# A change to a kernel

A Trainium2 kernel in raw Bass. Each change is traced through the code before it is run; then its result is given, and at the end why.

## The inputs

From the reference program:

~~~python
D_MODEL = 1024
BATCH = 1
SEQ = 256
DEPTH = 1
GRID_W = 64
CTX_LEN = 256
N_MIXERS = 2
N_HEADS = 16
HEAD_DIM = D_MODEL // N_HEADS
NA_MAX_ROWS = 8
NA_COLS = 16
POOL_SIZES = (2, 4, 8, 16)
N_POOL_GROUPS = len(POOL_SIZES)
POOL_GROUP_DIM = D_MODEL // N_POOL_GROUPS
N_EXPERTS = 32
TOP_K = 4
D_EXPERT = D_MODEL
SWIGLU_LIMIT = 7.0
SWIGLU_ALPHA = 1.702
RMS_EPS = 1e-6
N_ATTN_LAYERS = (DEPTH + N_MIXERS - 1) // N_MIXERS
N_POOL_LAYERS = DEPTH // N_MIXERS
kernel_name = 'hybrid_natten_pool_moe_dit'
_drawn_inputs = setup_inputs
def setup_inputs(seed: int = 0) -> dict:
    key = jax.random.key(seed)
    ks = jax.random.split(key, 20)
    f32 = jnp.float32
    D = D_MODEL
    nrm = lambda k, shape, s: jax.random.normal(k, shape, f32) * s
    return {
        'x': nrm(ks[0], (BATCH, SEQ, D), 1.0),
        'c': nrm(ks[1], (BATCH, D), 1.0),
        'ctx': nrm(ks[2], (BATCH, CTX_LEN, D), 1.0),
        'c_ctx': nrm(ks[3], (D,), 1.0),
        'ada_w': nrm(ks[4], (DEPTH, D, 6 * D), 0.5 * D ** -0.5),
        'ada_b': nrm(ks[5], (DEPTH, 6 * D), 0.02),
        'norm_g': 1.0 + nrm(ks[6], (DEPTH, 4, D), 0.05),
        'na_w_qkv': nrm(ks[7], (N_ATTN_LAYERS, D, 3 * D), D ** -0.5),
        'na_w_o': nrm(ks[8], (N_ATTN_LAYERS, D, D), D ** -0.5),
        'na_rpb': nrm(ks[9], (N_ATTN_LAYERS, N_HEADS, 2 * NA_MAX_ROWS - 1, 2 * NA_COLS - 1), 0.1),
        'pool_w': nrm(ks[10], (N_POOL_LAYERS, N_POOL_GROUPS, POOL_GROUP_DIM, POOL_GROUP_DIM), POOL_GROUP_DIM ** -0.5),
        'pool_b': nrm(ks[11], (N_POOL_LAYERS, N_POOL_GROUPS, POOL_GROUP_DIM), 0.02),
        'pool_scale': 1.0 + nrm(ks[12], (N_POOL_LAYERS, D), 0.1),
        'moe_w_router': nrm(ks[13], (DEPTH, D, N_EXPERTS), D ** -0.5),
        'moe_b_router': nrm(ks[14], (DEPTH, N_EXPERTS), 0.01),
        'moe_w_up': nrm(ks[15], (DEPTH, N_EXPERTS, D, 2 * D_EXPERT), D ** -0.5),
        'moe_b_up': nrm(ks[16], (DEPTH, N_EXPERTS, 2 * D_EXPERT), 0.02),
        'moe_w_down': nrm(ks[17], (DEPTH, N_EXPERTS, D_EXPERT, D), D_EXPERT ** -0.5),
        'moe_b_down': nrm(ks[18], (DEPTH, N_EXPERTS, D), 0.02),
    }
def setup_inputs(seed=0):
    import zlib
    import numpy as np
    out = dict(_drawn_inputs(seed))
    spreads = {}
    factors = {'na_rpb': 4.332, 'moe_b_up': 8.0, 'moe_b_down': 8.0, 'moe_b_router': 2.778}
    for name, (base, spread) in spreads.items():
        noise = np.random.default_rng([zlib.crc32(name.encode()), seed]).standard_normal(out[name].shape)
        drawn = base * np.exp(spread * noise) if base else spread * noise
        out[name] = __import__('jax').numpy.asarray(drawn.astype(out[name].dtype))
    for name, factor in factors.items():
        out[name] = (out[name] * factor).astype(out[name].dtype)
    return out
~~~

## The kernel

This version passes the check below. Parts that the changes do not touch are left out, as marked.

~~~python
from contextlib import ExitStack
import concourse.bass as bass
import numpy as np
from concourse import mybir
from concourse.alu_op_type import AluOpType as ALU
F32 = mybir.dt.float32
F32R = mybir.dt.float32r
BF16 = mybir.dt.bfloat16
I32 = mybir.dt.int32
ACT = mybir.ActivationFunctionType
AX = mybir.AxisListType
P = 128
D = 1024
TOK = 256
CTX = 256
KC = D // P
HEADS, HD = 16, 64
GRID_W, ROWS, WIN = 64, 4, 16
RPB_ROWS, RPB_COLS = 15, 31
E, TOPK = 32, 4
SLOTS = 64
TWICE = (6, 14, 22)
HALVES = (2, 4, 9, 11, 17, 19, 26, 28)
HALF_SLOTS = SLOTS // 2
SMALL_SHARE = TOK * TOPK * len(HALVES) // (E - 2)
MAX_EXTRA = SMALL_SHARE // (HALF_SLOTS + 1) + (TOK * TOPK - SMALL_SHARE) // (SLOTS + 1) + 1
SECOND = E - 1
FIXED_PLACES = E - 1
PLACE_OF = [p for p in range(FIXED_PLACES) for _ in range(2 if p in TWICE else 1)] + [FIXED_PLACES]
FIXED = len(PLACE_OF) - 1
NCOL = FIXED + 1 + MAX_EXTRA + 1
EPS = 1e-6
NEG = -1.0e30
NOT_A_LOGIT = -3.0e38
LIMIT, ALPHA = 7.0, 1.702
HALF = 512
RING = 12
ADA0, QK, VV, ADA1, ADA2, WO, EXP = 0, 8, 16, 20, 28, 36, 40
PER, UPS = 6, 4
BUFS = 9
BIAS_SLOTS, BIAS_ROWS = 10, 6
def build(nc, x, c, ctx_in, c_ctx, ada_w, ada_b, norm_g, w_qkv, w_o, rpb, w_router, b_router,
          w_up, b_up, w_down, b_down, out):
    with ExitStack() as st:
        def sb(name, shape, dt=F32):
            return st.enter_context(nc.sbuf_tensor(name, shape, dt))
        def also(name, shape):
            with nc.sbuf_tensor(name, shape, F32R) as tensor:
                return tensor
        def sem(name):
            return st.enter_context(nc.semaphore(name))
        pair = [st.enter_context(nc.psum_tensor(f"pair{i}", [P, 2, HALF], F32)) for i in range(4)]
        bank = [pair[i // 2][:, i % 2, :] for i in range(8)]
        ring_low = also("ring_low", [P, RING, 2048])
# ... lines 55 to 65 left out
        acc = hT_mem[:, 2048:4096].rearrange("p (t d) -> p t d", t=2)
# ... lines 67 to 81 left out
        y_high, y_low = v_round[:, 3072:3584], hT_low_mem[:, 512:1024]
# ... lines 83 to 89 left out
        tmp = v_mem[:, 0:2048].rearrange("p (t d) -> p t d", t=2)
        junk = v_mem[:, 2048:3072]
# ... lines 92 to 97 left out
        gate1, shift2, scale2, gate2 = mod
# ... lines 99 to 114 left out
        ident = sb("ident", [P, P])
        ones = sb("ones", [P, P])
        before = sb("before", [P, P])
# ... lines 118 to 154 left out
        gate_slot = sb("gate_slot", [P, 1])
        zeros = sb("zeros", [1, P + HALF], BF16)
        rank_col = sb("rank_col", [P, 2, NCOL])
        gate_col = sb("gate_col", [P, 2, NCOL])
        block_no = sb("block_no", [E, NCOL])
        whose_i = sb("whose_i", [1, NCOL], I32)
        total_i = sb("total_i", [1, 1], I32)
        turn = sb("turn", [E, NCOL])
        turn_rank = sb("turn_rank", [E, NCOL])
        middle, last_one, number = sb("middle", [E, 1]), sb("last_one", [E, 1]), sb("number", [E, 1])
        slot_in = [sem(f"slot_in{i}") for i in range(RING)]
        expert_in = [sem(f"expert_in{j}") for j in range(PER)]
        ring_free = sem("ring_free")
        split_step, x_split, ctx_high, ctx_split = sem("split_step"), sem("x_split"), sem("ctx_high"), sem("ctx_split")
        w_split, split_used = sem("w_split"), sem("split_used")
        in_g0, gcol_ready, cols_ready = sem("in_g0"), sem("gcol_ready"), sem("cols_ready")
        rowsT_done, mod_dve, mod_act = sem("rowsT_done"), sem("mod_dve"), sem("mod_act")
        in_c, in_adab, in_x, in_ctx = sem("in_c"), sem("in_adab"), sem("in_x"), sem("in_ctx")
        in_router, in_gain, in_res = sem("in_router"), sem("in_gain"), sem("in_res")
        in_bdown, in_bup, out_done = sem("in_bdown"), sem("in_bup"), sem("out_done")
        in_bias = [sem(f"in_bias{i}") for i in range(BIAS_SLOTS)]
        pool_step = sem("pool_step")
        consts = sem("consts")
        dve_step = sem("dve_step")
        adab_zero = sem("adab_zero")
# ... lines 180 to 199 left out
        tables_ready, rank_ready, bsel_ready, bup_split = sem("tables_ready"), sem("rank_ready"), sem("bsel_ready"), sem("bup_split")
# ... lines 201 to 209 left out
        part_done, acc_done = sem("part_done"), sem("acc_done")
        gated, fin_ready = sem("gated"), sem("fin_ready")
        def chunk_here(eng, n):
            eng.wait_ge(slot_in[n % RING], 16 * (n // RING + 1))
        def expert_chunk_here(eng, p, j):
            eng.wait_ge(expert_in[j], p * 16 + 16)
        def slot_of(n):
            return (n + 8) % RING
        def tiles(b):
            rows = HALF_SLOTS if isinstance(b, int) and b < FIXED and PLACE_OF[b] in HALVES else SLOTS
            return P // rows, rows, D * rows // P
        def expert_chunk(p, j):
            i = (PER * p + j) % BUFS
            if i == 0:
                return kT_mem[:, :]
            if i == 1:
                return tokens[:, :, :].rearrange("p a d -> p (a d)")
            if i == 8:
                return late[:, :]
            return ring[:, 2 * i - 4:2 * i - 2, :].rearrange("p s n -> p (s n)")
        def proj_here(eng, i):
            if i % 8 == 7:
                eng.wait_ge(split_used, i + 1)
            else:
                eng.wait_ge(proj_done, i + 1 - i // 8)
        def step_columns(s):
            what, k = s // KC, s % KC
            if what < 2:
                return slot_of(QK + k), slice(D * what, D * what + D)
            return slot_of(VV + k // 2), slice(D * (k % 2), D * (k % 2) + D)
        def token_rows(src):
            return src[0].rearrange("(t p) d -> p t d", p=P)
        def by_row(t):
            return t.rearrange("p (r c) -> p r c", c=GRID_W)
        def backwards(t):
            return by_row(t)[:, :, ::-1]
        def wchunk(n):
            return ring[:, slot_of(n), :]
        def wpair(n, i):
            return ring[:, slot_of(n + i // 2), D * (i % 2):D * (i % 2) + D]
        def load_bias(eng, h):
            s = h % BIAS_SLOTS
            for half in range(2):
                first = (h * RPB_ROWS + 5 - half) * RPB_COLS + 15 - (GRID_W - 1)
                src = bass.AP(rpb.tensor, first, [[1, GRID_W], [RPB_COLS, BIAS_ROWS], [1, GRID_W]])
                dst = bias[64 * half:64 * half + 64, s, :]
                eng.dma_start(dst.rearrange("p (i c) -> p i c", i=BIAS_ROWS), src).then_inc(in_bias[s], 16)
        def number_of_blocks(eng):
            eng.wait_ge(tables_ready, 1)
            return eng.value_load(total_i[0:1, 0:1], min_val=FIXED + 1, max_val=FIXED + 1 + MAX_EXTRA)
        LAST_BANKS = ((6, 7), (0, 1))
        TR_BANK = [2 + i % 6 for i in range(8)]
        BC1 = [(0, 0), (0, 1), (0, 2), (0, 3)]
        DUOS = HEADS
        MASK_AT = [5 + i for i in range(HEADS - BIAS_SLOTS)]
        BC_AT = [1, 3, 5, 7]
        ADA2_AT = 10
        block = st.enter_context(nc.Block())
        @block.sync
        def _(sp):
            ada_k = ada_w[0].rearrange("(k p) n -> k p n", p=P)
            qkv_k = w_qkv[0].rearrange("(k p) n -> k p n", p=P)
            v_2k = w_qkv[0].rearrange("(j k p) n -> j p k n", p=P, k=2)
            wo_2k = w_o[0].rearrange("(j k p) n -> j p k n", p=P, k=2)
            def source(n):
                if n < QK:
                    return ada_k[n - ADA0, :, 0:2048]
                if n < VV:
                    return qkv_k[n - QK, :, 0:2048]
                if n < ADA1:
                    return v_2k[n - VV, :, :, 2048:3072]
                if n < ADA2:
                    return ada_k[n - ADA1, :, 2048:4096]
                if n < WO:
                    return ada_k[n - ADA2, :, 4096:6144]
                return wo_2k[n - WO, :, :, :]
            def load(n):
                if n >= RING:
                    sp.wait_ge(ring_free, n - RING + 1)
                src = source(n)
                dst = wchunk(n)
                if len(src.shape) == 3:
                    dst = dst.rearrange("p (k n) -> p k n", k=2)
                sp.dma_start(dst, src).then_inc(slot_in[n % RING], 16)
            sp.dma_start(tokens[:, 0:2, :], token_rows(x)).then_inc(in_x, 16)
            for n in range(4):
                load(n)
            sp.dma_start(tokens[:, 2:4, :], token_rows(ctx_in)).then_inc(in_ctx, 16)
            for n in range(4, ADA1):
                load(n)
            sp.wait_ge(tr_done, 8)
            for h in range(BIAS_SLOTS):
                load_bias(sp, h)
            for n in range(ADA1, WO):
                load(n)
            for h in range(BIAS_SLOTS, HEADS):
                sp.wait_ge(bias_used, 2 * ((h - BIAS_SLOTS) // 2 + 1))
                load_bias(sp, h)
            for n in range(WO, EXP):
# ... lines 309 to 311 left out
            def load_chunk(e, j, p):
                src = (up_2k[bass.ds(e, 1), j] if j < UPS else down_4k[bass.ds(e, 1), j - UPS])
                sp.dma_start(expert_chunk(p, j), src.rearrange("a p n -> (a p) n")).then_inc(expert_in[j], 16)
            def load_expert(e, p, chunks=range(PER)):
                for j in chunks:
                    sp.wait_ge(ring_free, EXP + PER * p + j - BUFS + 1)
                    sp.wait_ge(expert_in[j], 16 * p)
                    load_chunk(e, j, p)
            sp.wait_ge(ring_free, ADA2 + 1)
            sp.dma_start(bup, b_up[0]).then_inc(in_bup, 16)
            for j in range(3, PER):
                sp.wait_ge(ring_free, ADA2 + 2 * (j - 2) + 2)
                load_chunk(0, j, 0)
            sp.wait_ge(s_done, DUOS)
            load_chunk(0, 0, 0)
            sp.wait_ge(bias_used, DUOS)
            load_chunk(0, 1, 0)
            sp.wait_ge(bup_split, 1)
            load_chunk(0, 2, 0)
            for j in range(2):
                sp.wait_ge(ring_free, WO + 2 * j + 2)
                sp.wait_ge(expert_in[j], 16)
                load_chunk(SECOND, j, 1)
            sp.wait_ge(h2_ready, 2)
            load_expert(SECOND, 1, range(2, PER))
            sp.wait_ge(tables_ready, 1)
            for p in range(2, FIXED_PLACES):
                b = PLACE_OF.index(p)
                load_expert(sp.value_load(whose_i[0:1, b:b + 1], min_val=0, max_val=E - 1), p)
            last_block = number_of_blocks(sp)
            with sp.Fori(FIXED, last_block) as b:
                e = sp.value_load(whose_i[0:1, bass.ds(b, 1)], min_val=0, max_val=E - 1)
                for j in range(PER):
                    sp.wait_ge(ring_free, b * PER + (EXP + PER * (FIXED_PLACES - FIXED - 1) + j + 1))
                    load_chunk(e, j, FIXED_PLACES)
            for t in range(2):
                for i in range(2):
                    h = slice(HALF * i, HALF * i + HALF)
                    sp.wait_ge(fin_ready, 2 * t + (i + 1))
                    sp.dma_start(out[0][P * t:P * t + P, h], tmp[:, t, h]).then_inc(out_done, 16)
            sp.wait_ge(out_done, 64)
        @block.gpsimd
        def _(pool):
            g = nc.gpsimd
            n = 0
            g.memset(ones[:, :], 1.0).then_inc(pool_step, 1)
            g.memset(ident[:, :], 0.0).then_inc(pool_step, 1)
            g.memset(zeros[:, :], 0.0)
            g.memset(neghalf[:, :], -0.5).then_inc(consts, 1)
            g.iota(slot_no[:, :, :], [[0, 2], [1, SLOTS]], base=1, channel_multiplier=0,
                   allow_small_or_imprecise_dtypes=True).then_inc(consts, 1)
            pool.wait_ge(pool_step, 2)
            for j in range(4):
                pool.wait_ge(consts, 2 + j)
                g.iota(pmod[32 * j:32 * j + 32, :], [[0, 1]], base=0, channel_multiplier=1,
                       allow_small_or_imprecise_dtypes=True).then_inc(consts, 1)
            pool.wait_ge(consts, 6)
            g.iota(block_no[:, :], [[1, NCOL]], base=0, channel_multiplier=0,
                   allow_small_or_imprecise_dtypes=True).then_inc(consts, 1)
            pool.wait_ge(consts, 7)
            g.affine_select(out=ident[:, :], in_=ident[:, :], compare_op=ALU.not_equal, fill=1.0, base=0,
# ... lines 373 to 375 left out
            def powers(k, cols):
                pool.wait_ge(ms_ready, k + 1)
                g.tensor_tensor(rstd[:, k, 0:cols], ms[:, k, 0:cols], neghalf[:, 0:1].to_broadcast([P, cols]),
                                ALU.pow).then_inc(rstd_ready, 1)
# ... lines 380 to 385 left out
            for j in range(2):
                pool.wait_ge(pool_step, 2 + j)
                g.iota(qcol[64 * j:64 * j + 64, :], [[0, 1]], base=GRID_W - 1, channel_multiplier=-1,
                       allow_small_or_imprecise_dtypes=True).then_inc(pool_step, 1)
            pool.wait_ge(pool_step, 4)
            g.iota(wmask[:, :], [[1, GRID_W]], base=0, channel_multiplier=0,
                   allow_small_or_imprecise_dtypes=True).then_inc(pool_step, 1)
            pool.wait_ge(pool_step, 5)
            g.tensor_scalar(qcol[:, :], qcol[:, :], -float(WIN // 2), 0.0, ALU.add, ALU.max).then_inc(pool_step, 1)
# ... lines 395 to 408 left out
            def gain_row(i):
                if i == 1:
                    pool.wait_ge(split_used, 24)
                else:
                    pool.wait_ge(bc_dve, 2 * i - 2)
                pool.dma_start(gain, norm_g[0][i:i + 1, :].to_broadcast([P, D])).then_inc(in_gain, 16)
            def mask_bias(h):
                s = h % BIAS_SLOTS
                pool.wait_ge(in_bias[s], 32 * (h // BIAS_SLOTS + 1))
                rows8 = bias[:, s, :].rearrange("p (i c) -> p i c", c=GRID_W)
                g.tensor_tensor(rows8, rows8, wmask[:, :].unsqueeze(1).to_broadcast([P, BIAS_ROWS, GRID_W]),
                                ALU.add).then_inc(bias_ready, 1)
# ... lines 421 to 438 left out
        def _(sc):
# ... lines 440 to 478 left out
            def take_shift2(i):
                sc.wait_ge(bc_done, 2 + i + 1)
                s.activation(shift2[:, HALF * i:HALF * i + HALF], bank[7][:, :], ACT.Copy).then_inc(bc_act, 1)
            def softmax_exp(m):
                sc.wait_ge(max_ready, m + 1)
                if m >= 2:
                    sc.wait_ge(pT_done, m - 1)
                for j in range(2):
                    s.activation(probs[2 * (m % 2) + j], pair[m % 2][:, j, :], ACT.Exp, bias=nmax[:, m % 2, j:j + 1],
                                 accum_out=psum_p[:, m % 2, j:j + 1]).then_inc(exp_ready, 1)
            def take_probsT(m):
                sc.wait_ge(pT_done, m + 1)
                if m >= 2:
                    sc.wait_ge(o_done, m - 1)
                a = 2 * (m % 2)
                s.activation(probsT[:, a:a + 2, :, :].rearrange("p u k t -> p (u k t)"),
                             pair[2][:, :, :].rearrange("p u c -> p (u c)"), ACT.Copy).then_inc(pT_ready, 1)
            def turn_rows(g, first_row):
                sc.wait_ge(rows_ready, g + 1)
                for j in range(2):
                    row = first_row + 32 * j
                    k = KC * (g - 1) + 4 * j
                    sc.dma_start(ada_rows[k:k + 4, :], adab[row:row + 1, g, :].rearrange("a (m p) -> a m p", p=P)).then_inc(in_rows, 16)
# ... lines 502 to 512 left out
            def take_exp_gate(t):
                sc.wait_ge(exp_gate_in, t + 1)
                s.activation(small[:, 8 + t, :], small[:, t, :], ACT.Exp, bias=nmax[:, 0, t:t + 1]).then_inc(exp_gate, 1)
            def take_x1T(t, half):
                i = 2 * t + half
                sc.wait_ge(x1T_done, i + 1)
                s.activation(x1T[:, 4 * half:4 * half + 4, P * t:P * t + P], bank[i][:, :].rearrange("p (k t) -> p k t", k=4),
                             ACT.Copy).then_inc(x1T_ready, 1)
            def take_part_logit(t):
                sc.wait_ge(part_logit_done, t + 1)
                s.activation(part_logit[:, t, :], bank[4 + 2 * t][:, 0:P], ACT.Copy).then_inc(part_logit_ready, 1)
# ... lines 524 to 526 left out
            for t in range(2):
                if t == 1:
                    sc.wait_ge(ssq_ready, 7)
                for i in range(2):
                    if (t, i) != (1, 1):
                        sc.wait_ge(wo_done, 2 * t + i + 1)
                    else:
                        sc.wait_ge(ring_free, EXP)
                    s.activation(junk[:, HALF * i:HALF * i + HALF], bank[4 + 2 * t + i][:, :], ACT.Square,
                                 accum_out=ssq2[:, t, i:i + 1]).then_inc(ssq_ready, 1)
# ... lines 537 to 541 left out
                sc.wait_ge(ssq_ready, 6 + 3 * t)
                s.activation(junk, x1[:, t, :], ACT.Square, accum_out=ssq3[:, t:t + 1]).then_inc(ssq_ready, 1)
            for half in range(2):
                take_x1T(1, half)
# ... lines 546 to 548 left out
            def take_xe(b):
                sc.wait_ge(gather_done, b + 1)
                s.activation(xe, bank[3][:, :], ACT.Copy).then_inc(xe_ready, 1)
            def take_xT(b):
                sc.wait_ge(xeT_done, b + 1)
                s.activation(xT, bank[3][:, :].rearrange("p (j s) -> p j s", j=4), ACT.Copy).then_inc(xT_ready, 1)
# ... lines 555 to 559 left out
            s.activation(rT, bank[7][0:E, 0:TOK], ACT.Copy).then_inc(rT_ready, 1)
            def block_step(b, is_first=False):
                sc.wait_ge(combT_done, b + 1)
                if not is_first:
                    sc.wait_ge(combT_ready, b)
                    sc.wait_ge(y_split, b)
                s.activation(comb_gates, bank[4][:, 0:TOK], ACT.Copy, accum_out=gate_slot[:, :]).then_inc(slot_gates, 1)
                sc.wait_ge(glu_ready, b + 1)
                s.activation(sig, glu, ACT.Sigmoid, scale=ALPHA).then_inc(sig_ready, 1)
                take_xe(b + 1)
                sc.wait_ge(aT_high, b + 1)
                s.activation(aT[:, 2:4, :], bank[4][:, 0:TOK].rearrange("p (j s) -> p j s", j=2),
                             ACT.Copy).then_inc(aT_act, 1)
                take_xT(b + 1)
                sc.wait_ge(y_done, b + 1)
                sc.wait_ge(slot_gates, b + 1)
                if not is_first:
                    sc.wait_ge(part_done, b * 4 + 4)
                s.activation(y_high, bank[2][:, :], ACT.Copy, scale=gate_slot[:, 0:1]).then_inc(y_ready, 1)
            block_step(0, is_first=True)
            last_block = number_of_blocks(sc)
            with sc.Fori(1, last_block) as b:
                block_step(b)
            for t in range(2):
                sc.wait_ge(acc_done, last_block * 4 + (2 * t + 2))
                sc.wait_ge(ssq_ready, 10 + t)
                s.activation(junk, acc[:, t, :], ACT.Square,
                             accum_out=ssq4[:, t:t + 1]).then_inc(ssq_ready, 1)
        @block.vector
        def _(ve):
            d = nc.vector
            steps = [0]
            def step(ins):
                ins.then_inc(dve_step, 1)
                steps[0] += 1
                ve.wait_ge(dve_step, steps[0])
            d.memset(adab[:, :, :], 0.0).then_inc(adab_zero, 1)
            d.memset(condT[:, :, :], 0.0).then_inc(cond_ready, 1)
            ve.wait_ge(c_sig, 1)
# ... lines 599 to 627 left out
            def mean_squares(k, src, cols):
                d.tensor_scalar(ms[:, k, 0:cols], src, 1.0 / D, EPS, ALU.mult, ALU.add).then_inc(ms_ready, 1)
            for part in range(2):
                ve.wait_ge(ssq_ready, 2 * part + 2)
                mean_squares(part, ssq[:, 2 * part:2 * part + 2], 2)
                ve.wait_ge(rstd_ready, part + 1)
                for t in range(2 * part, 2 * part + 2):
                    d.tensor_scalar(tokens[:, t, :], tokens[:, t, :], rstd[:, part, t % 2:t % 2 + 1], None,
                                    ALU.mult).then_inc(mod_ready, 1)
            def take_rows(g):
                ve.wait_ge(ring_free, (ADA0, ADA1, ADA2)[g] + KC)
                if g == 0:
                    ve.wait_ge(in_adab, 32)
                else:
                    ve.wait_ge(rowsT_done if g == 1 else bc_done, (1, 4)[g - 1])
                b = (0, 7, 7)[g]
                rows = adab[:, g, :]
                d.tensor_tensor(rows, bank[b][:, :], rows, ALU.add).then_inc(rows_ready, 1)
# ... lines 646 to 655 left out
            def modulate_even(part, chunks=range(0, KC, 2)):
                for k in chunks:
                    h = hT[:, k, TOK * part:TOK * part + TOK]
                    d.tensor_scalar(h, h, scol[:, k % 4, k // 4, part:part + 1], hcol[:, k % 4, k // 4, part:part + 1],
                                    ALU.mult, ALU.add).then_inc(mod_dve, 1)
            def split_x(j):
                ve.wait_ge(mod_dve, j + 1)
                ve.wait_ge(mod_act, j + 1)
                h = hT[:, 2 * j:2 * j + 2, 0:TOK]
                step(d.tensor_copy(h_high[j][:, :, 0:TOK], h))
                d.tensor_tensor(hT_low[:, 2 * j:2 * j + 2, 0:TOK], h, h_high[j][:, :, 0:TOK], ALU.subtract).then_inc(x_split, 1)
            def high_ctx(j):
                ve.wait_ge(mod_dve, 4 + j + 1)
                ve.wait_ge(mod_act, 4 + j + 1)
                d.tensor_copy(h_high[j][:, :, TOK:2 * TOK], hT[:, 2 * j:2 * j + 2, TOK:2 * TOK]).then_inc(ctx_high, 1)
            def split_weights(s):
                if s < 8:
                    chunk_here(ve, QK + s)
                elif s >= 16 and s % 2 == 0:
                    chunk_here(ve, VV + (s - 16) // 2)
                if s >= 2:
                    ve.wait_ge(split_used, s - 1)
                slot, cols = step_columns(s)
                w = ring[:, slot, cols]
                step(d.tensor_copy(w_high[s % 2], w))
                d.tensor_tensor(ring_low[:, slot, cols], w, w_high[s % 2], ALU.subtract).then_inc(w_split, 1)
            def take_projections(what):
                for i in range(8 * what + 1, 8 * what + 8, 2):
                    proj_here(ve, i)
                    if what == 0:
                        d.tensor_scalar(by_row(qT[:, i, :]), backwards(bank[i % 8][:, 0:TOK]), HD ** -0.5, None, ALU.mult).then_inc(proj_dve, 1)
                    elif what == 1:
                        d.tensor_copy(kT[:, i - 8, :], bank[i % 8][:, :]).then_inc(proj_dve, 1)
                    else:
                        d.tensor_copy(v[:, (i - 16) // 2, HALF:D], bank[i % 8][:, :]).then_inc(proj_dve, 1)
# ... lines 691 to 711 left out
            def make_gate1(i):
                ve.wait_ge(in_gain, 16)
                ve.wait_ge(bc_done, i + 1)
                h = slice(HALF * i, HALF * i + HALF)
                d.tensor_tensor(gate1[:, h], bank[7][:, :], gain[:, h], ALU.mult).then_inc(bc_dve, 1)
            def scores(m):
                p, t = m // 2, m % 2
                ve.wait_ge(s_done, m + 1)
                if t == 0:
                    ve.wait_ge(bias_ready, 2 * p + 2)
                sl, b0 = pair[m % 2][:, :, 0:256], 2 * p % BIAS_SLOTS
                d.tensor_tensor(sl, sl, bias[:, b0:b0 + 2, 2 * GRID_W * (1 - t):2 * GRID_W * (1 - t) + 256], ALU.add).then_inc(bias_used, 1)
                ve.wait_ge(bias_used, m + 1)
                if m >= 2:
                    ve.wait_ge(exp_ready, 2 * m - 2)
                d.tensor_reduce(nmax[:, m % 2, :], pair[m % 2][:, :, :], AX.X, ALU.max, negate=True).then_inc(max_ready, 1)
            def invert(m):
                ve.wait_ge(exp_ready, 2 * m + 2)
                if m >= 2:
                    ve.wait_ge(prob_ready, 2 * m - 2)
                d.reciprocal(rinv[:, m % 2, :], psum_p[:, m % 2, :]).then_inc(sum_inv, 1)
            def take_o(p):
                ve.wait_ge(o_done, 2 * p + 2)
                d.tensor_copy(by_row(oT[:, p, :]), backwards(bank[6][:, 0:TOK])).then_inc(o_ready, 1)
# ... lines 736 to 750 left out
            def scale_router():
                ve.wait_ge(in_router, 32)
                ve.wait_ge(colsT_done, 1)
                d.tensor_copy(shift2_col, bank[7][:, 0:KC])
                step(d.scalar_tensor_tensor(scale2_col, bank[7][:, KC:2 * KC], 1.0, gcol[:, KC:2 * KC], ALU.add, ALU.mult))
                d.tensor_tensor(wr2, wr[:, :, :], scale2_col.unsqueeze(2).to_broadcast([P, KC, E]), ALU.mult).then_inc(wr_ready, 1)
                step(d.tensor_tensor(wr_shift, wr[:, :, :], shift2_col.unsqueeze(2).to_broadcast([P, KC, E]), ALU.mult))
                d.tensor_scalar(ident4, slot_no[:, 0, 0:E], pmod[:, 0:1], 1.0, ALU.subtract, ALU.is_equal)
                d.tensor_reduce(wr_sum, wr_shift.rearrange("p k e -> p e k"), AX.X, ALU.add).then_inc(wr_ready, 1)
# ... lines 760 to 779 left out
            def choose(t):
                ve.wait_ge(logit_done, t + 1)
                ve.wait_ge(logit0_ready, 1)
                step(d.scalar_tensor_tensor(logit[:, t, :], bank[5 + 2 * t][:, 0:E], rstd[:, 3 + 2 * t, 0:1], logit0,
                                            ALU.mult, ALU.add))
                step(d.max(top[:, t, 0:8], logit[:, t, :]))
                d.tensor_scalar(nmax[:, 0, t:t + 1], top[:, t, 0:1], -1.0, None, ALU.mult).then_inc(exp_gate_in, 1)
                step(d.memset(top[:, t, TOPK:8], NOT_A_LOGIT))
                step(d.match_replace(rest[:, t, :], top[:, t, 0:8], logit[:, t, :], NOT_A_LOGIT))
                d.tensor_tensor(mask[:, t, :], rest[:, t, :], logit[:, t, :], ALU.not_equal).then_inc(mask_ready, 1)
# ... lines 790 to 819 left out
            def make_pick(ranks, b):
                for t in range(2):
                    ins = d.tensor_scalar(pick[:, t, :], slot_no[:, 0, :], ranks[:, t, bass.ds(b, 1)], None, ALU.is_equal)
                ins.then_inc(pick_ready, 1)
            def make_comb(ranks, gates, b):
                for t in range(2):
                    ins = d.tensor_scalar(comb[:, t, :, :], slot_no[:, :, :], ranks[:, t, bass.ds(b, 1)],
                                          gates[:, t, bass.ds(b, 1)], ALU.is_equal, ALU.mult)
                ins.then_inc(comb_ready, 1)
            def make_bsel(b):
                d.tensor_copy(bsel, owner3[:, bass.ds(b, 1)].to_broadcast([3 * E, SLOTS])).then_inc(bsel_ready, 1)
# ... lines 831 to 888 left out
            ins = d.tensor_copy(gate_col[:, :, :], bank[5][:, 2 * NCOL:4 * NCOL].rearrange("p (t b) -> p t b", t=2))
            ins.then_inc(tables_ready, 1)
            ve.wait_ge(tables_ready, 1)
            def add_part(t, b, is_first=False, banks=(6, 7)):
                ve.wait_ge(part_done, b * 4 + (2 * t + 2))
                for n in range(2):
                    dst = acc[:, t, HALF * n:HALF * n + HALF]
                    if is_first:
                        d.tensor_copy(dst, bank[banks[n]][:, :]).then_inc(acc_done, 1 + (4 if (t, n) == (0, 0) else 0))
                    else:
                        d.tensor_tensor(dst, dst, bank[banks[n]][:, :], ALU.add).then_inc(acc_done, 1)
            def block_step(b, is_first=False, is_second=False):
                ve.wait_ge(gather_done, b + 1)
                make_pick(rank_col, b + 1)
                if not (is_first or is_second):
                    ve.wait_ge(acc_done, b * 4)
                if not is_first:
                    add_part(0, b, is_second)
                    add_part(1, b, is_second)
                ve.wait_ge(slot_gates, b + 1)
                d.tensor_scalar(combT, comb_gates.rearrange("p (t s) -> p t s", t=2), 0.0, None, ALU.is_gt).then_inc(combT_ready, 1)
                ve.wait_ge(glu_done, b + 1)
                d.tensor_scalar(glu, bank[0][:, :], LIMIT, None, ALU.min).then_inc(glu_ready, 1)
                ve.wait_ge(glu_ready, b + 1)
                ve.wait_ge(sig_ready, b + 1)
                d.tensor_tensor(glu, glu, sig, ALU.mult).then_inc(pre_ready, 1)
                ve.wait_ge(lin_done, b + 1)
                d.tensor_scalar(lin, bank[1][:, :], LIMIT, -LIMIT, ALU.min, ALU.max).then_inc(lin_ready, 1)
                ve.wait_ge(pre_ready, b + 1)
                ve.wait_ge(lin_ready, b + 1)
                d.scalar_tensor_tensor(act, lin, 1.0, glu, ALU.add, ALU.mult).then_inc(act_ready, 1)
                ve.wait_ge(aT_low, b + 1)
                d.tensor_copy(aT[:, 0:2, :], bank[5][:, 0:TOK].rearrange("p (j s) -> p j s", j=2)).then_inc(aT_dve, 1)
                make_bsel(b + 1)
                make_comb(rank_col, gate_col, b + 1)
                ve.wait_ge(y_ready, b + 1)
                d.scalar_tensor_tensor(y_low, bank[2][:, :], gate_slot[:, 0:1], y_high, ALU.mult, ALU.subtract).then_inc(y_split, 1)
            block_step(0, is_first=True)
            block_step(1, is_second=True)
            last_block = number_of_blocks(ve)
            with ve.Fori(2, last_block) as b:
                block_step(b)
            ve.wait_ge(acc_done, last_block * 4)
            def gate_rows(t):
                ve.wait_ge(acc_done, last_block * 4 + (2 * t + 2))
                d.tensor_tensor(tmp[:, t, :], acc[:, t, :], gate2[:, :], ALU.mult).then_inc(gated, 1)
            def last_mean(t):
                ve.wait_ge(ssq_ready, 11 + t)
                mean_squares(6 + t, ssq4[:, t:t + 1], 1)
            def finish(t):
                ve.wait_ge(gated, t + 1)
                ve.wait_ge(rstd_ready, 7 + t)
                for i in range(2):
                    h = slice(HALF * i, HALF * i + HALF)
                    d.scalar_tensor_tensor(tmp[:, t, h], tmp[:, t, h], rstd[:, 6 + t, 0:1], x1[:, t, h],
                                           ALU.mult, ALU.add).then_inc(fin_ready, 1)
            add_part(0, last_block, banks=LAST_BANKS[0])
            add_part(1, last_block, banks=LAST_BANKS[1])
            last_mean(0)
            gate_rows(0)
            last_mean(1)
            finish(0)
            gate_rows(1)
            finish(1)
        @block.tensor
        def _(pe):
            mm, tr = nc.tensor.matmul, nc.tensor.transpose
            pe.wait_ge(consts, 9)
            pe.wait_ge(c_silu, 1)
            pe.wait_ge(in_g0, 32)
            tr(bank[1][:, 2 * KC:4 * KC], grow, ident[0:2 * KC, 0:2 * KC])
            tr(bank[1][:, 0:2 * KC], csig, ident[0:2 * KC, 0:2 * KC]).then_inc(c_T, 1)
            pe.wait_ge(cond_ready, 2)
            def idle_products(dst, count):
                for _ in range(count):
                    mm(dst[:, 0:P], ident[:, :], ident[:, :], start=True, stop=True)
            def transpose_tokens(i):
                t, k0 = i // 2, 4 * (i % 2)
                pe.wait_ge(mod_ready, t + 1)
                if i >= 6:
                    pe.wait_ge(tr_act, i - 5)
                for j in range(4):
                    last = tr(bank[TR_BANK[i]][:, P * j:P * j + P], tokens[:, t, P * (k0 + j):P * (k0 + j) + P], ident[:, :])
                last.then_inc(tr_done, 1)
            def ada(g, b):
                for k in range(KC):
                    n = (ADA0, ADA1, ADA2)[g] + k
                    chunk_here(pe, n)
                    for j in range(4):
                        last = mm(bank[b][32 * j:32 * j + 32, :], condT[:, k, :], wchunk(n)[:, HALF * j:HALF * j + HALF],
                                  start=k == 0, stop=k == KC - 1)
                    last.then_inc(ring_free, 1)
                    if g == 0:
                        for i in {3: (0, 1), 4: (2, 3), 6: (4, 5), 7: (6, 7)}.get(k, ()):
                            transpose_tokens(i)
            def broadcast(g, jobs, banks):
                for (r, j), b in zip(jobs, banks):
                    mm(bank[b][:, :], sel[32 * j:32 * j + 32, r, :], adab[32 * j:32 * j + 32, g, :],
                       start=True, stop=True).then_inc(bc_done, 1)
            ada(0, 0)
            pe.wait_ge(rows_ready, 1)
# ... lines 990 to 1022 left out
            def score(m):
                p, t = m // 2, m % 2
                if m >= 2:
                    pe.wait_ge(exp_ready, 2 * m - 2)
                for j in range(2):
                    p0 = HD * j
                    last = mm(pair[m % 2][:, j, :], qT[p0:p0 + HD, p, P * t:P * t + P], kT[p0:p0 + HD, p, :],
                              start=True, stop=True)
                last.then_inc(s_done, 1)
            def transpose_probs(m):
                pe.wait_ge(prob_ready, 2 * m + 2)
                if m >= 1:
                    pe.wait_ge(pT_ready, m)
                for j in range(2):
                    for kc in range(4):
                        last = tr(pair[2][:, j, P * kc:P * kc + P], probs[2 * (m % 2) + j][:, P * kc:P * kc + P], ident[:, :])
                last.then_inc(pT_done, 1)
            def mix(m):
                p, t = m // 2, m % 2
                pe.wait_ge(pT_ready, m + 1)
                if t == 0 and p >= 1:
                    pe.wait_ge(o_ready, p)
                for kc in range(4):
                    for j in range(2):
                        h = 2 * p + j
                        last = mm(bank[6][HD * j:HD * j + HD, P * t:P * t + P], v[:, kc, HD * h:HD * h + HD],
                                  probsT[:, 2 * (m % 2) + j, kc, :], start=kc == 0, stop=kc == 3)
                last.then_inc(o_done, 1)
# ... lines 1051 to 1127 left out
            pe.wait_ge(mask_ready, 2)
            mm(bank[0][:, E:2 * E], before[:, :], mask[:, 1, :], start=False, stop=True).then_inc(rank_done, 1)
            idle_products(bank[4], 3)
            pe.wait_ge(h2_ready, 2)
            def gather(b, frees=False):
                parts, rows, cols = tiles(b)
                pe.wait_ge(pick_ready, b + 1)
                for t in range(2):
                    for n in range(parts):
                        last = mm(bank[3][rows * n:rows * n + rows, 0:cols], pick[:, t, 0:rows], h2[:, t, cols * n:cols * n + cols],
                                  start=t == 0, stop=t == 1)
                        if (t, n) == (0, 0) and frees:
                            last.then_inc(ring_free, 1)
                last.then_inc(gather_done, 1)
            def transpose_xe(b):
                pe.wait_ge(xe_ready, b + 1)
                for j in range(KC // tiles(b)[0]):
                    c0 = 2 * P * (j // 2) + j % 2
                    last = tr(bank[3][:, P * j:P * j + P], xe[:, c0:c0 + 2 * P - 1:2], ident[:, :])
                last.then_inc(xeT_done, 1)
# ... lines 1148 to 1162 left out
            mm(bank[6][0:E, 8:10], before[0:E, 0:E], classes, start=True, stop=True)
            mm(bank[6][0:E, 10:12], ones[0:E, 0:E], classes, start=True, stop=True).then_inc(heavy_counted, 1)
            def count_extra():
                pe.wait_ge(over_ready, 1)
                mm(bank[6][0:E, 12:13], before[0:E, 0:E], over, start=True, stop=True).then_inc(first_done, 1)
            def make_tables():
                pe.wait_ge(owner_ready, 1)
                pe.wait_ge(rT_ready, 1)
                mm(bank[6][0:1, 64:64 + NCOL], pmod[0:E, 0:1], owner, start=True, stop=True)
                mm(bank[6][0:1, 128:129], over, ones[0:E, 0:1], start=True, stop=True)
                for t in range(2):
                    mm(bank[5][:, NCOL * t:NCOL * t + NCOL], rT[:, P * t:P * t + P], owner, start=True, stop=False)
                    mm(bank[5][:, NCOL * t:NCOL * t + NCOL], ones[0:E, :], base, start=False, stop=True)
                for t in range(2):
                    last = mm(bank[5][:, NCOL * (2 + t):NCOL * (3 + t)], gT[:, P * t:P * t + P], owner, start=True, stop=True)
                last.then_inc(tables_done, 1)
            def combine(t, b, banks=(6, 7)):
                is_start = isinstance(b, int) and b == 1
                if banks == (6, 7) and not (is_start and t == 0):
                    pe.wait_ge(acc_done, b * 4 + 2 * t)
                if is_start:
                    pe.wait_ge(in_bdown, 16)
                    pe.wait_ge(tables_ready, 1)
                    for n in range(2):
                        mm(bank[banks[n]][:, :], gT[:, P * t:P * t + P], bdown[:, HALF * n:HALF * n + HALF],
                           start=True, stop=False)
                for part in (y_high, y_low):
                    for n in range(2):
                        last = mm(bank[banks[n]][:, :], combT[64 * n:64 * n + 64, t, :], part[64 * n:64 * n + 64, :],
                                  start=part is y_high and not is_start, stop=part is y_low)
                        if part is y_low:
                            last.then_inc(part_done, 1 + (4 if is_start and (t, n) == (0, 0) else 0))
            def nothing(start):
                return mm(bank[2][:, :], zeros[:, 0:P], zeros[:, P:P + HALF], start=start, stop=not start)
            def block_step(b, p, is_first=False, is_again=False, is_last=True):
                parts, rows, cols = tiles(b)
                def up_out(half, n):
                    out_ = bank[half][rows * n:rows * n + rows, 0:cols]
                    return out_ if parts == 2 else out_.rearrange("p (c j) -> p c j", j=2)
                def up_columns(w, half, n):
                    c0 = D * half + HALF * (n if parts == 2 else n // 2)
                    if parts == 2:
                        return w[:, c0:c0 + HALF]
                    return w[:, c0:c0 + HALF].rearrange("p (c u j) -> p u c j", u=2, j=2)[:, n % 2, :, :]
                def up(half, k):
                    w = expert_chunk(p, k // 2)[:, 2 * D * (k % 2):2 * D * (k % 2) + 2 * D]
                    per = KC // parts
                    r0 = rows * (k // per)
                    for n in range(parts):
                        last = mm(up_out(half, n), xT[:, k % per, r0:r0 + rows], up_columns(w, half, n),
                                  start=is_first and k == 0, stop=k == KC - 1)
                    return last
                def add_bias(half):
                    for n in range(parts):
                        ins = mm(up_out(half, n), bsel[:, 0:rows], up_columns(bup_parts, half, n),
                                 start=not is_first, stop=False)
                        if (half, n) == (0, 0) and not (is_first or is_again):
                            ins.then_inc(ring_free, 1)
                def chunk_arrived(j):
                    if not is_again:
                        expert_chunk_here(pe, place_no, j)
                def up_chunk(j):
                    chunk_arrived(j)
                    for k in (2 * j, 2 * j + 1):
                        up(0, k)
                        last = up(1, k)
                    if is_last:
                        last.then_inc(ring_free, 1)
                place_no = p if is_fixed(b) else b + (FIXED_PLACES - FIXED)
                if not is_first:
# ... lines 1233 to 1276 left out
                    for j in range(2):
                        last = tr(bank[4][:, P * j:P * j + P], act[:, 2 + j:HALF:4], ident[:, :])
                    last.then_inc(aT_high, 1)
                transpose_xe(b + 1)
                pe.wait_ge(aT_dve, b + 1)
                pe.wait_ge(aT_act, b + 1)
                if parts > 2:
                    nothing(start=True)
                for k in range(KC):
                    half, j = k // 4, k % 4
                    if j == 0:
                        chunk_arrived(UPS + half)
                    w = expert_chunk(p, UPS + half)[:, D * j:D * j + D]
                    per = KC // parts
                    r0 = rows * (k // per)
                    for n in range(parts):
                        c0 = cols * n % HALF
                        last = mm(bank[2][rows * n:rows * n + rows, c0:c0 + cols], aT[:, k % per, r0:r0 + rows],
                                  w[:, cols * n:cols * n + cols], start=k == 0 and parts == 2, stop=k == KC - 1 and parts == 2)
                    if k == 3 and is_last:
                        last.then_inc(ring_free, 1)
                if parts > 2:
                    last = nothing(start=False)
                last.then_inc(y_done, 1)
            def is_fixed(b):
                return isinstance(b, int)
            pe.wait_ge(bup_split, 1)
            for b in range(FIXED):
                p = PLACE_OF[b]
                block_step(b, p, is_first=b == 0, is_again=b > 0 and PLACE_OF[b - 1] == p, is_last=PLACE_OF[b + 1] != p)
            last_block = number_of_blocks(pe)
            with pe.Fori(FIXED, last_block) as b:
                block_step(b, FIXED_PLACES)
            pe.wait_ge(y_split, last_block)
            pe.wait_ge(combT_ready, last_block)
            combine(0, last_block, LAST_BANKS[0])
            combine(1, last_block, LAST_BANKS[1])
_INS = ["x", "c", "ctx", "c_ctx", "ada_w", "ada_b", "norm_g", "na_w_qkv", "na_w_o", "na_rpb", "moe_w_router",
        "moe_b_router", "moe_w_up", "moe_b_up", "moe_w_down", "moe_b_down"]
def kernel(**inputs):
    import concourse.bacc as bacc
    from concourse.bass_utils import run_bass_kernel_spmd
    nc = bacc.Bacc("TRN2", target_bir_lowering=False, num_devices=1, dynamic_dma_scratch_size=4096)
    arrays, args = {}, []
    for name in _INS:
        a = np.ascontiguousarray(inputs[name])
        arrays[f"in_{name}"] = a
        args.append(nc.dram_tensor(f"in_{name}", a.shape, mybir.dt.from_np(a.dtype), kind="ExternalInput").ap())
    args.append(nc.dram_tensor("out_x", (1, TOK, D), F32, kind="ExternalOutput").ap())
# ... lines 1326 to 1329 left out
~~~

## The check

Each version is built for the chip and then run in the instruction-level simulator with its race detector on. The run must end, and the outputs must be finite and agree with the reference within bounds. A version can fail by a data race, a semaphore race, a deadlock, NaN or inf, wrong values, a read of memory that it has not written, or a refusal by the build. The simulator fills memory that was never written with NaN and refuses most reads of bytes that still belong to an earlier tile. The race detector takes semaphore waits and drains, with what follows from them, as order. Queue order serves between TensorE's matmuls and transposes, except in the row-tile case below; on another engine it does not order a compute instruction's write after an earlier compute instruction's read, whatever the distance. It also counts as data races, when nothing orders them, two engines on one PSUM bank and 32-partition quadrant, reads included; two matmuls from different row tiles of one tiling mode into one bank and quadrant; and two Pool instructions in which different Q7 cores both read or both write the same 16 partitions, the cores being counted from each operand's start partition. A wait on an engine's compute instruction covers its earlier compute instructions. Most reads of SBUF or PSUM bytes last written under another tensor's name are refused, padding included.

## Change 1, to the kernel above

~~~diff
--- before.py
+++ after.py
@@ -39,6 +39,7 @@
 PER, UPS = 6, 4
 BUFS = 9
 BIAS_SLOTS, BIAS_ROWS = 10, 6
+SUMS_AT = 5
 def build(nc, x, c, ctx_in, c_ctx, ada_w, ada_b, norm_g, w_qkv, w_o, rpb, w_router, b_router,
           w_up, b_up, w_down, b_down, out):
     with ExitStack() as st:
@@ -164,6 +165,7 @@
         middle, last_one, number = sb("middle", [E, 1]), sb("last_one", [E, 1]), sb("number", [E, 1])
         slot_in = [sem(f"slot_in{i}") for i in range(RING)]
         expert_in = [sem(f"expert_in{j}") for j in range(PER)]
+        last_in = sem("last_in")
         ring_free = sem("ring_free")
         split_step, x_split, ctx_high, ctx_split = sem("split_step"), sem("x_split"), sem("ctx_high"), sem("ctx_split")
         w_split, split_used = sem("w_split"), sem("split_used")
@@ -258,6 +260,7 @@
             eng.wait_ge(tables_ready, 1)
             return eng.value_load(total_i[0:1, 0:1], min_val=FIXED + 1, max_val=FIXED + 1 + MAX_EXTRA)
         LAST_BANKS = ((6, 7), (0, 1))
+        carried_rows = pair[3][:, :, :].rearrange("p a n -> p (a n)")
         TR_BANK = [2 + i % 6 for i in range(8)]
         BC1 = [(0, 0), (0, 1), (0, 2), (0, 3)]
         DUOS = HEADS
@@ -341,9 +344,14 @@
             last_block = number_of_blocks(sp)
             with sp.Fori(FIXED, last_block) as b:
                 e = sp.value_load(whose_i[0:1, bass.ds(b, 1)], min_val=0, max_val=E - 1)
-                for j in range(PER):
+                for j in range(PER - 1):
                     sp.wait_ge(ring_free, b * PER + (EXP + PER * (FIXED_PLACES - FIXED - 1) + j + 1))
                     load_chunk(e, j, FIXED_PLACES)
+                sp.wait_ge(ring_free, b * PER + (EXP + PER * (FIXED_PLACES - FIXED - 1) + PER))
+                for half, landed in enumerate((expert_in[PER - 1], last_in)):
+                    n = slice(2 * D * half, 2 * D * half + 2 * D)
+                    rows = down_4k[bass.ds(e, 1), 1].rearrange("a p n -> (a p) n")
+                    sp.dma_start(expert_chunk(FIXED_PLACES, PER - 1)[:, n], rows[:, n]).then_inc(landed, 16)
             for t in range(2):
                 for i in range(2):
                     h = slice(HALF * i, HALF * i + HALF)
@@ -581,9 +589,12 @@
             with sc.Fori(1, last_block) as b:
                 block_step(b)
             for t in range(2):
-                sc.wait_ge(acc_done, last_block * 4 + (2 * t + 2))
+                if t == 0:
+                    sc.wait_ge(part_done, last_block * 4 + 2)
+                else:
+                    sc.wait_ge(acc_done, last_block * 4 + 2)
                 sc.wait_ge(ssq_ready, 10 + t)
-                s.activation(junk, acc[:, t, :], ACT.Square,
+                s.activation(junk, carried_rows if t == 0 else acc[:, t, :], ACT.Square,
                              accum_out=ssq4[:, t:t + 1]).then_inc(ssq_ready, 1)
         @block.vector
         def _(ve):
@@ -930,8 +941,12 @@
                 block_step(b)
             ve.wait_ge(acc_done, last_block * 4)
             def gate_rows(t):
-                ve.wait_ge(acc_done, last_block * 4 + (2 * t + 2))
-                d.tensor_tensor(tmp[:, t, :], acc[:, t, :], gate2[:, :], ALU.mult).then_inc(gated, 1)
+                if t == 0:
+                    ve.wait_ge(part_done, last_block * 4 + 2)
+                else:
+                    ve.wait_ge(acc_done, last_block * 4 + 2)
+                rows = carried_rows if t == 0 else acc[:, t, :]
+                d.tensor_tensor(tmp[:, t, :], rows, gate2[:, :], ALU.mult).then_inc(gated, 1)
             def last_mean(t):
                 ve.wait_ge(ssq_ready, 11 + t)
                 mean_squares(6 + t, ssq4[:, t:t + 1], 1)
@@ -942,7 +957,6 @@
                     h = slice(HALF * i, HALF * i + HALF)
                     d.scalar_tensor_tensor(tmp[:, t, h], tmp[:, t, h], rstd[:, 6 + t, 0:1], x1[:, t, h],
                                            ALU.mult, ALU.add).then_inc(fin_ready, 1)
-            add_part(0, last_block, banks=LAST_BANKS[0])
             add_part(1, last_block, banks=LAST_BANKS[1])
             last_mean(0)
             gate_rows(0)
@@ -1176,20 +1190,26 @@
                 for t in range(2):
                     last = mm(bank[5][:, NCOL * (2 + t):NCOL * (3 + t)], gT[:, P * t:P * t + P], owner, start=True, stop=True)
                 last.then_inc(tables_done, 1)
-            def combine(t, b, banks=(6, 7)):
+            def carry(t, banks):
+                for n in range(2):
+                    mm(bank[banks[n]][:, :], ident[:, :], acc[:, t, HALF * n:HALF * n + HALF], start=True, stop=False)
+            def combine(t, b, banks=(6, 7), carried=False):
                 is_start = isinstance(b, int) and b == 1
-                if banks == (6, 7) and not (is_start and t == 0):
+                if not carried and banks == (6, 7) and not (is_start and t == 0):
                     pe.wait_ge(acc_done, b * 4 + 2 * t)
+                has_biases = isinstance(b, int) and b == SUMS_AT
                 if is_start:
+                    pe.wait_ge(tables_ready, 1)
+                if has_biases:
                     pe.wait_ge(in_bdown, 16)
-                    pe.wait_ge(tables_ready, 1)
                     for n in range(2):
                         mm(bank[banks[n]][:, :], gT[:, P * t:P * t + P], bdown[:, HALF * n:HALF * n + HALF],
                            start=True, stop=False)
+                opened = has_biases or carried
                 for part in (y_high, y_low):
                     for n in range(2):
                         last = mm(bank[banks[n]][:, :], combT[64 * n:64 * n + 64, t, :], part[64 * n:64 * n + 64, :],
-                                  start=part is y_high and not is_start, stop=part is y_low)
+                                  start=part is y_high and not opened, stop=part is y_low)
                         if part is y_low:
                             last.then_inc(part_done, 1 + (4 if is_start and (t, n) == (0, 0) else 0))
             def nothing(start):
@@ -1286,6 +1306,8 @@
                     half, j = k // 4, k % 4
                     if j == 0:
                         chunk_arrived(UPS + half)
+                    if k == KC - 2 and not is_fixed(b):
+                        pe.wait_ge(last_in, b * 16 + 16 * (1 - FIXED))
                     w = expert_chunk(p, UPS + half)[:, D * j:D * j + D]
                     per = KC // parts
                     r0 = rows * (k // per)
@@ -1307,9 +1329,11 @@
             last_block = number_of_blocks(pe)
             with pe.Fori(FIXED, last_block) as b:
                 block_step(b, FIXED_PLACES)
+            pe.wait_ge(acc_done, last_block * 4 + 0)
+            carry(0, LAST_BANKS[0])
             pe.wait_ge(y_split, last_block)
             pe.wait_ge(combT_ready, last_block)
-            combine(0, last_block, LAST_BANKS[0])
+            combine(0, last_block, LAST_BANKS[0], carried=True)
             combine(1, last_block, LAST_BANKS[1])
 _INS = ["x", "c", "ctx", "c_ctx", "ada_w", "ada_b", "norm_g", "na_w_qkv", "na_w_o", "na_rpb", "moe_w_router",
         "moe_b_router", "moe_w_up", "moe_b_up", "moe_w_down", "moe_b_down"]
~~~

### Trace

1. Hunks in order.
- `SUMS_AT = 5`: a new constant for the block index of the bias sums.
- `last_in`: a new semaphore.
- `carried_rows`: pair[3] as [P, 1024], that is, banks 6 and 7.
- SP dynamic loop: chunk 5 is loaded as two column halves, signalled on `expert_in[5]` and `last_in`.
- ACT tail: t=0 squares `carried_rows` after `part_done` 4L+2 (L = `last_block`); t=1 waits for `acc_done` 4L+2.
- DVE `gate_rows`: the same source and waits.
- DVE tail: `add_part(0, last_block, ...)` is removed.
- PE `carry` and `combine(..., carried)`: identity times acc opens banks 6 and 7; the `gT`/`bdown` products move from b==1 to b==5.
- PE down loop: a `last_in` wait at k==6 in dynamic blocks.
- PE tail: a wait for `acc_done` 4L, the carry, then the combines.

2. Split load, counts. `PLACE_OF` has 31 + 3 + 1 = 35 entries, so FIXED = 34. The first dynamic trip is b=34. `place_no` = 34 - 3 = 31, so PE waits for `expert_in[5]` at 31*16+16 = 512. Places 0..30 gave 496, and the first half gives 16 more: 512. `last_in` waits for 34*16 + 16*(1-34) = 16, from one second-half DMA. At b=35 the values are 528 and 32. For the last trip L-1, the `last_in` wait is 16*(L-34), equal to the number of trips times 16.

3. Split load, bytes. `expert_chunk(31, 5)`: (186+5)%9 = 2, giving `ring[:, 0:2, :]` as [P, 4096]. The slices are 0:2048 and 2048:4096. The source index `down_4k[bass.ds(e, 1), 1]` is what `load_chunk` forms for j=5, with the same rearrange. PE reads `w = ...[:, D * j:D * j + D]`: k=4 and 5 use columns 0:2048, k=6 and 7 use 2048:4096. `chunk_arrived` at k=4 covers the first half, and the new wait at k=6 stands before the first read of the second.

4. Could two trips' DMAs overlap on `last_in`, or overwrite a half in use? At b=34, SP waits for `ring_free` 204+40-24+6 = 226, which is 40+186: every chunk through place 30. At b=35 it is 232. The chunk-5 release for a block comes from the next block's `add_bias` product, `ins.then_inc(ring_free, 1)`, on PE after the k=7 products. The Trainium skill's TensorE page says matmuls start and complete in program order, so 232 implies that the `last_in` 16 wait and all reads of ring slots 0,1 are past. Each trip's increments are ordered after the previous wait.

5. Bias move, block 1. `combine(t, 1)` still waits for `tables_ready`, which guards banks 6 and 7 against the table work. `opened` is False, so y_high starts the group, including at t=0 where there is no `acc_done` wait. The part counts are unchanged: 5+1+1+1 = 8. `add_part(..., is_second)` copies into acc, again 8.

6. Bias move, block 5. b=5 is an int below 34, so the branch is traced once per t, assuming the left-out body of `block_step` calls `combine(t, b)` for each later block as the counts imply. At t=0 the wait is `acc_done` 20, which is the total after block 4 (4*4+4). At t=1 it is 22. Then `gT` times `bdown` starts both banks and y_high, y_low add with start=False. The biases enter once per t. The y rows there come from block 4, a half block, but the combine shape [64 rows, 512] is common to both sizes.

7. Are `gT` and `bdown` still intact at block 5? Their allocations are left out. What is written after block 1 and not before? The block's working buffers (pick, xe, xT, glu, sig, lin, act, aT, y, combT, bsel) are all written in block 0 already. The nine expert buffers all have loads by chunk 8 (place 1, j=2), issued without waiting for the `combine` of block 1. Acc's first write is in block 1: acc[:, 0] precedes the old t=1 bias product, but acc[:, 1] follows it. An alias with acc[:, 1] alone would break, and nothing printed suggests it. `in_bdown` is now waited for later, and no other printed instruction relied on it.

8. Carry. PE waits for `acc_done` 4L. After block 1 the count is 8 and each block adds 4, so after block L-1 it is 4L. That covers both acc[:, 0] writes and the DVE reads of banks 6 and 7. Operands: `ident` is its own F32 tensor. Acc is a view of `hT_mem`, whose declaration is left out; DVE writes and PE reads it under that one name. Was it possibly float32r? The split code forms separate `h_high` and `hT_low`, so `hT` looks like plain F32. Out is [128, 512], one bank each.

9. Group rules. `carry` starts bank 6 and bank 7; nothing else writes them before `combine(0, ..., carried=True)`, whose y_high has start=False. The PSUM bits set by the carry make the products add. Carry uses 128 rows; the combine uses rows 0:64 for bank 6 and 64:128 for bank 7, so each bank sees one row tile of the 64-row mode, while the carry is of another mode. The sum is acc plus the last block's part.

10. Removed `add_part(0, ...)`. Its wait was `part_done` 4L+2 and it gave two `acc_done` increments. Now `acc_done` reaches 4L+2 after `add_part(1)`, whose own wait is `part_done` 4L+4. ACT t=1 and `gate_rows(1)` both wait for 4L+2, so both acc[:, 1] halves are complete. No remaining wait asks for 4L+4.

11. ACT and DVE both read banks 6 and 7: a collision? ACT t=0 waits for `part_done` 4L+2 and `ssq_ready` 10, then lifts `ssq_ready` to 11. DVE runs `add_part(1)` on banks 0 and 1, then `last_mean(0)` waits for `ssq_ready` 11, then `gate_rows(0)` reads. ACT's read has finished, so the bank pair is ordered. ACT t=1 reads SBUF acc only. PE writes banks 0 and 1 meanwhile.

12. Lost transitivity for ACT's junk write? The former wait implied all DVE work in block L-1. PE now waits for `y_split` L, the last DVE instruction of that block, before the `part_done` increments, so it is still implied. Banks 0 and 1 are written by `combine(1)` after the same wait.

13. Legality: `gate_rows(0)` has one PSUM and one SBUF input; the ACT read is 1024 fp32, below the 4K PSUM limit. `junk` and `tmp[:, 0, :]` are [P, 1024]. `tmp` and `junk` are disjoint from acc, so the carry's read meets no writer.

14. Deadlock check at the tail: PE needs `acc_done` 4L and `y_split` L, both from block L-1; ACT needs PE; DVE needs PE, then ACT; ACT t=1 needs `add_part(1)`, which precedes DVE's wait on ACT. No cycle.

15. Weighing: no fault found. The riskiest new access is the ACT and DVE pair on banks 6 and 7, closed by `ve.wait_ge(ssq_ready, 11 + t)` standing before `gate_rows(0)`. The residual risk is the unseen placement of `bdown`/`gT` and the dtype of `hT_mem`. The forecast is that the version passes.

Verdict before the run: it passes the check (chance of passing: 83 in 100).

### Result

The version passed the check. It also gave the right result on a Trainium2 chip.

## Why change 1 passed

A near version deadlocked:

~~~text
DeadlockException: Deadlock detected!
simulate(): machine quiescent with 8 timeline(s) still parked — deadlock:
  The program has branches, so an instruction said to be still to come may never run.
  Core 0: ACT is stuck at I-2215 (EventSemaphore, just before kernel.py:597): part_done (Sem242) is 144 and must be >= 146. Everything found on this core that adds to it has run; PE I-8058 (Matmult, kernel.py:1211) is the last in program order.
  Core 0: SP is stuck at I-1760 (DMACopy, kernel.py:359): fin_ready (Sem245) is 0 and must be >= 1. DVE I-2956 (TensorScalarPtr, kernel.py:958) would add 1, but comes 5 instructions after I-2947, where DVE is stuck; 3 more instructions would add to it.
[cut]
~~~

From that version to this one:

~~~diff
--- before.py
+++ after.py
@@ -591,5 +591,5 @@
             for t in range(2):
                 if t == 0:
-                    sc.wait_ge(part_done, last_block * 4 + 6)
+                    sc.wait_ge(part_done, last_block * 4 + 2)
                 else:
                     sc.wait_ge(acc_done, last_block * 4 + 2)
@@ -943,5 +943,5 @@
             def gate_rows(t):
                 if t == 0:
-                    ve.wait_ge(part_done, last_block * 4 + 6)
+                    ve.wait_ge(part_done, last_block * 4 + 2)
                 else:
                     ve.wait_ge(acc_done, last_block * 4 + 2)
~~~

The tail is the easiest place to break. `add_part(0, last_block, ...)` is gone, so ACT and DVE read the rows of t=0 directly from banks 6 and 7, and both need a `part_done` value that PE really reaches.

By the code, `combine` at block 1 adds 5+1+1+1 = 8 and each later block adds 4. With L for `last_block`, `part_done` is therefore 4L after block L-1. `combine(0, last_block, LAST_BANKS[0], carried=True)` raises it to 4L+2, when both banks hold acc plus the last part. `combine(1, ...)` ends at 4L+4, and nothing adds more. `sc.wait_ge(part_done, last_block * 4 + 2)` and the same wait in `gate_rows` are thus exact.

The near version asked for 4L+6. Its message gives 144 present against 146 wanted, which fits L = 35: 4L+4 = 144. ACT never runs its last squares, so `ssq_ready` never reaches 11. DVE is likely stuck at that wait in `last_mean(0)`, and SP waits for `fin_ready` at 0.

The rest follows from order. `pe.wait_ge(acc_done, last_block * 4 + 0)` puts the carry after the previous accumulation. The carry opens both banks with start=True, and the products add with start=False. `last_mean(0)` keeps DVE's bank read after ACT's, as the rule on two engines in one bank requires.

The trace in hindsight. The forecast was right. Steps 8 to 11 and 14 carried it, through the acc total, the group opening, the bank order and the absence of a cycle. One gap: step 10 found 4L+2 as the removed call's wait and 4L+4 as that of `add_part(1)`, and step 5 counted 8 for block 1, but no step summed `part_done` to its final 4L+4. That is the count on which the near version died; step 14 just says that ACT needs PE.

Steps 6 and 7 rested on left-out lines (the `combine` call in `block_step`, the place of `gT` and `bdown`), and step 8 guessed the dtype of `hT_mem`. The pass settles these doubts for the simulator, and the correct chip run agrees.

To carry over. When readers move from an accumulated copy to the PSUM banks themselves, sum every increment of the semaphore they now wait on, to its final total, and check that the awaited value is both reached and late enough for the banks read.
